# Hybrid block of mLSTM, cross-attention, neighbourhood attention, gated merging and feed-forward

A Trainium2 kernel in Tile, and a series of changes to it. Each change is traced through the code, then its result is given.

`hybrid_block` keeps 512 tokens as columns and multiplies them with weight blocks that `weights` streams in a fixed order: loads run up to three blocks ahead, those of `T4` nine, and each block is split into a high and a low F32R part one block ahead. `proj` accumulates three matmuls per 128-row slice in PSUM, and between and inside projections `step` resumes generators such as `ml_all` and `xa_all`, which issue the mixing branches piece by piece. The `sum_steps` generator builds sums of weight quarters in the DRAM tiles `wsum`, at rates listed in `SUMS`, and the `dn` products read them later. Working tiles rotate through tagged slots ("scr" has 7, "tiny" 12, "R" and "H" 4, "nab" and "E" 2), and tracked dependencies on tiles in SBUF, PSUM and DRAM order the engines and DMAs.

## The inputs

The reference program's inputs, by name, type and shape:

~~~text
x: float32 [1, 512, 1024]
mem: float32 [1, 256, 1024]
mix_norm_g: float32 [1, 1024]
w_in: float32 [1, 1024, 7184]
b_ml_igate: float32 [1, 2, 4]
b_ml_fgate: float32 [1, 2, 4]
w_ml_conv: float32 [1, 3, 1024]
b_ml_conv: float32 [1, 1024]
ml_norm_g: float32 [1, 512]
na_rpb: float32 [1, 8, 15, 31]
mem_norm_g: float32 [1, 1024]
w_mem_kv: float32 [1, 1024, 1024]
b_merge_gate: float32 [1, 3072]
w_br_ml: float32 [1, 512, 1024]
w_br_na: float32 [1, 512, 1024]
w_br_xa: float32 [1, 512, 1024]
w_out: float32 [1, 1024, 1024]
ffn_norm_g: float32 [1, 1024]
w_ffn_up: float32 [1, 1024, 5632]
w_ffn_conv: float32 [1, 3, 2816]
b_ffn_conv: float32 [1, 2816]
w_ffn_down: float32 [1, 2816, 1024]
final_norm_g: float32 [1024]
~~~

## The kernel

This version passes the check below. Parts that the changes do not touch are left out, as marked.

~~~python
import math
from contextlib import ExitStack
import numpy as np
import concourse.bass as bass
import concourse.tile as tile
from concourse import mybir
from concourse.masks import make_identity
from concourse._compat import with_exitstack
F32 = mybir.dt.float32
F32R = mybir.dt.float32r
AF = mybir.ActivationFunctionType
ALU = mybir.AluOpType
AX = mybir.AxisListType
P = 128
S = 512
D = 1024
KT = D // P
NT = S // P
M = 256
DFF = 2816
FT = DFF // P
HF = FT // 2
HB = (HF + 1) // 2
Hf = S // 2
NU = 15
WARM = 14
RM, RB = 0.7, 1.45
RATE = 1.0
EPS = 1e-6
NEG = -1e30
BW = 1088
GAP = 16
HI256 = 48
HWD, HWT = 544, 576
UNIT = 2112
ROWS, GW = 8, 64
CW = (0, 8, 24, 32)
C_ML = (128.0 ** -0.5) / 4.0
XSC = 128.0 ** -0.5
GK = math.sqrt(2.0 / math.pi) * 0.044715
GC = 1.0 / 0.044715
TMC, TMK = (272, 512, 256), (4, 2, 4)
CUTS = ((0, 128, 256, 512, 1024), (0, 1024))
VEC = {}
_o = 0
for _n, _w in (("ffn_g", 8), ("mem_g", 8), ("fin_g", 8), ("mlw", 24), ("mlb", 8),
               ("mgb", 24), ("ffw", 66), ("ffb", 22), ("mlng", 4)):
    VEC[_n] = _o
    _o += _w
NVEC = _o
SUMS = {"nak": 0.5, ("g", 0): 0.75, ("g", 2): 1.0, "out": 0.5, "ua": 0.5}
PRODUCTS = (("B11", "T3"), ("B21", "T1", "T2", "B22", "T4"))
QUARTERS = ("B11", "B12", "B21", "B22")
def block_list():
    L = []
    for i in range(4):
        L.append((("mlq", i), 1024))
    for f in range(4):
        L.append((("mlk", f), 1024))
    for c in range(3):
        for h in range(8 // TMK[c]):
            L.append((("tm", c, h), TMK[c] * TMC[c]))
    for n in ("xaq", "o", "memk", "memv", "naq", "nak"):
        for f in range(4):
            L.append(((n, f), 1024))
    for br in range(3):
        for fp in range(4):
            for f in (2 * fp, 2 * fp + 1) if br < 2 else range(8 if fp == 0 else 0):
                L.append((("g", br, f), 1024))
            L.append((("br", br, fp), 1024))
    for f in range(8):
        L.append((("out", f), 1024))
    for hh in range(2):
        for f in range(HF * hh, HF * (hh + 1)):
            L.append((("ua", f), 1024))
            L.append((("uu", f), 1024))
        for p in PRODUCTS[hh]:
            for i in range(HB):
                L.append((("dn", p, i), min(2, HF - 2 * i) * 512))
    return L
BLOCKS = block_list()
BINDEX = {}
_off = 0
for _i, (_k, _n) in enumerate(BLOCKS):
    if _k[0] == "dn":
        BINDEX[_k] = (_i, P * 1024 * _k[2], _n)
        continue
    BINDEX[_k] = (_i, _off, _n)
    _off += P * _n
QSIZE = P * 512 * HF
QCUT = (0, P * 512 * 4, P * 512 * 8, QSIZE)
QOFF = {}
# ... lines 93 to 95 left out
WTOTAL = _off
BCOLS = {n: (lambda k: P) for n in ("mlk", "o", "xaq", "memk", "naq", "nak", "g", "out", "ua", "uu")}
BCOLS.update({n: (lambda k: 512) for n in ("mlq", "memv", "dn")})
BCOLS["tm"] = lambda k: TMC[k[1]]
BCOLS["br"] = lambda k: 256
@with_exitstack
def hybrid_block(ctx, tc, xg, xT, memT, wflat, vecs, gbias, nabias, out):
    nc = tc.nc
    V, A, G, PE, SY = nc.vector, nc.scalar, nc.gpsimd, nc.tensor, nc.sync
    cp = ctx.enter_context(tc.tile_pool(name="cp", bufs=1))
    wp = ctx.enter_context(tc.tile_pool(name="wp", bufs=3))
    up = ctx.enter_context(tc.tile_pool(name="up", bufs=NU))
    sp = ctx.enter_context(tc.tile_pool(name="sp", bufs=7))
    tp = ctx.enter_context(tc.tile_pool(name="tp", bufs=2))
    mmp = ctx.enter_context(tc.tile_pool(name="mmp", bufs=4, space=bass.MemoryType.PSUM))
    atp = ctx.enter_context(tc.tile_pool(name="atp", bufs=4, space=bass.MemoryType.PSUM))
    dp = ctx.enter_context(tc.tile_pool(name="dp", bufs=1, space=bass.MemoryType.DRAM))
    uid = [0]
    def nm(s):
        uid[0] += 1
        return f"{s}_{uid[0]}"
    def unit(dt=F32):
        return up.tile([P, UNIT], dt, tag="unit", name=nm("u"))
    def scr(n=512):
        return sp.tile([P, S], F32, tag="scr", name=nm("s"))[:, :n]
    def tiny(n):
        return tp.tile([P, 32], F32, tag="tiny", name=nm("y"), bufs=12)[:, :n]
    def mmps():
        return mmp.tile([P, 512], F32, tag="mm", name=nm("mm"))
    def atps():
        return atp.tile([P, 512], F32, tag="at", name=nm("at"))
    wsum = {(n, c): dp.tile([QCUT[c + 1] - QCUT[c]], F32, name=f"wsum_{n}_{c}") for n in ("T1", "T2", "T3", "T4") for c in range(3)}
    wide = lambda a: a.rearrange("(p n) -> p n", n=1024)
    def quarter(n, c):
        return wide(wsum[n, c] if (n, c) in wsum else wflat[QOFF[n] + QCUT[c]:QOFF[n] + QCUT[c + 1]])
    def sum_steps():
        for d, n, m in (("T3", "B12", "B22"), ("T1", "B11", "B12"), ("T2", "T1", "B22"), ("T4", "T2", "B21")):
            for i in range(6):
                after = yield
                c = i % 3
                mark = G.tensor_copy(tiny(1), after[:, 0:1].bitcast(F32)).ins
# ... lines 137 to 144 left out
    def sum_step(rate, ws):
        nsum[0] += rate
        if nsum[0] >= 1:
            nsum[0] -= 1
            try:
                sums.send(ws[0][1])
            except StopIteration:
                pass
    raws, split = {}, {}
    RAW_AHEAD, SPLIT_AHEAD = 3, 1
    st = {"raw": 0, "split": 0}
    def emit_raw(i):
        key, n = BLOCKS[i]
        _, off, _ = BINDEX[key]
        if key[:2] == ("dn", "T4"):
            c = key[2] // 2
            src = wsum["T4", c][off - QCUT[c]:off - QCUT[c] + P * n].rearrange("(p n) -> p n", p=P)
            raws[i] = r0[2 * key[2]:2 * key[2] + n // S]
            for j, r in enumerate(raws[i]):
                SY.dma_start(r, src[:, j * S:(j + 1) * S])
            return
        r = wp.tile([P, BW], F32, tag="raw", name=nm("wr"), bufs=3)
        raws[i] = r
        if i < 2:
            return [(r[:, a:b], wflat[off + P * a:off + P * b].rearrange("(p n) -> p n", p=P))
                    for a, b in zip(CUTS[i], CUTS[i][1:])]
        src = wflat
        if key[0] == "dn":
            c = key[2] // 2
            src, off = (wsum[key[1], c], off - QCUT[c]) if (key[1], c) in wsum else (wflat, QOFF[key[1]] + off)
        SY.dma_start(r[:, :n], src[off:off + P * n].rearrange("(p n) -> p n", p=P))
    def halves(i):
        n, c = BLOCKS[i][1], BCOLS[BLOCKS[i][0][0]](BLOCKS[i][0])
        k = n // c
        k0 = k if n <= HWD else (k + 1) // 2
        return c, [(0, k0)] + ([(k0, k)] if k0 < k else [])
    lw = []
    def lastw(k):
        if not lw:
            lw.extend(unit(F32R) for _ in range(3))
        q = slice(k % 2 * 1024, k % 2 * 1024 + 512)
        return lw[k // 2][:, q], lw[k // 2][:, q.start + 512:q.stop + 512]
    def emit_split(i):
        key, n = BLOCKS[i]
        r = raws.pop(i)
        c, hs = halves(i)
        split[i] = []
        for a, b in hs:
            m = (b - a) * c
            if key[:2] == ("dn", "T4") and key[2] >= 3:
                h, l = lastw(2 * (key[2] - 3) + a)
            else:
                h = wp.tile([P, HWT], F32R, tag="hi", name=nm("wh"), bufs=4)
                l = wp.tile([P, HWT], F32R, tag="lo", name=nm("wl"), bufs=4)
                if key[:2] == ("tm", 2):
                    h = h[:, HI256:]
            for u, v in ((0, P), (P, 2 * P), (2 * P, m)) if i == 0 and a == 0 else ((0, m),):
                src = r[a] if key[:2] == ("dn", "T4") else r[:, a * c + u:a * c + v]
                if i == 0 and u == 0:
                    st["wh1"] = V.tensor_copy(h[:, u:v], src).ins
                else:
                    st["hi"] = A.activation(h[:, u:v], src, AF.Copy).ins
                st["lo"] = V.tensor_tensor(l[:, u:v], src, h[:, u:v].bitcast(F32), op=ALU.subtract).ins
            for k in range(a, b):
                q = slice((k - a) * c, (k - a + 1) * c)
                split[i].append((h[:, q], l[:, q]))
    def weights(key):
        i, _, n = BINDEX[key]
        while st["raw"] <= min(i + RAW_AHEAD, len(BLOCKS) - 1):
            if st["raw"] not in raws:
                emit_raw(st["raw"])
            st["raw"] += 1
        if key[:2] in (("dn", "T2"), ("dn", "B22")):
            k = key[2] - 3 + (0 if key[1] == "T2" else HB)
            if 0 <= k < HB:
                emit_raw(BINDEX["dn", "T4", k][0])
        while st["split"] <= min(i + SPLIT_AHEAD, len(BLOCKS) - 1):
            emit_split(st["split"])
            st["split"] += 1
        return split.pop(i)
    def mm3(ps, lh, ll, rh, rl, start, stop):
        PE.matmul(ps, lh, rh, start=start, stop=False)
        PE.matmul(ps, lh, rl, start=False, stop=False)
        st["mm"] = PE.matmul(ps, ll, rh, start=False, stop=stop).ins
    def split_act(h, l, src, scale=1.0):
        A.activation(h, src, AF.Copy, scale=scale)
        V.scalar_tensor_tensor(l, src, scale, h.bitcast(F32), op0=ALU.mult, op1=ALU.subtract)
    vec = cp.tile([P, NVEC], F32, name="vec")
    gb = cp.tile([P, 16], F32, name="gbf")
    def vcol(name, i):
        o = VEC[name] + i
        return vec[:, o:o + 1]
    xk = []
    def load_x(k):
        if k < KT:
            t = scr()
            SY.dma_start(t, xT[k])
            xk.append(t)
    one = nc.const_aps.tensor(1.0, [P, 256], mybir.dt.bfloat16)
# ... lines 244 to 246 left out
    xgt = cp.tile([P, KT + S], F32, name="xgt")
    xk.append(xgt[:, KT:])
    xgc = KT + S // 2
    w0, w1 = emit_raw(0), emit_raw(1)
    st["raw"] = 2
    A.dma_start(*w0[0])
    SY.dma_start(xgt[:, :xgc], xg[:P * xgc].rearrange("(p n) -> p n", p=P))
    SY.dma_start(xgt[:, xgc:], xg[P * xgc:].rearrange("(p n) -> p n", p=P))
    A.dma_start(*w0[1])
    SY.dma_start(*w0[2])
    wk = unit()[:, :2 * P]
    koff = BINDEX[("mlk", 0)][1]
    SY.dma_start(wk.rearrange("p (f n) -> p f n", f=2),
                 wflat[koff:koff + 2 * P * D].rearrange("(f p n) -> p f n", f=2, p=P)[:, :, :P])
    load_x(1)
    SY.dma_start(*w0[3])
    load_x(2)
    SY.dma_start(*w1[0])
    load_x(3)
    A.activation(cp.tile([P, 2], F32, name="first"), nc.const_aps.tensor(1.0, [P, 2], F32), AF.Tanh)
    SY.dma_start(vec, vecs)
    cp.tile([P, GAP], F32, name="gap")
    ident = cp.tile([P, P], F32, name="ident")
    make_identity(nc, ident)
    ones = cp.tile([P, P], F32, name="ones")
    G.memset(ones, 1.0)
    onesr = cp.tile([P, P], F32R, name="onesr")
    G.memset(onesr.bitcast(F32), 1.0)
    nhalf = cp.tile([P, 16], F32, name="nhalf")
    G.memset(nhalf, -0.5)
    msk = []
    for d in range(2):
        sgn = 1 if d == 0 else -1
        m = cp.tile([P, P], F32, name=f"msk{d}")
# ... lines 281 to 285 left out
    for i in range(2):
        t = cp.tile([P, 514], F32, name=f"pad{i}")
# ... lines 288 to 290 left out
    mgbh = cp.tile([P, 24], F32, name="mgbh")
    V.tensor_scalar(mgbh, vec[:, VEC["mgb"]:VEC["mgb"] + 24], 0.5, None, op0=ALU.mult)
    ngh = cp.tile([P, 4], F32, name="ngh")
    V.tensor_scalar(ngh, vec[:, VEC["mlng"]:VEC["mlng"] + 4], 0.5, None, op0=ALU.mult)
    def two_parts(acc, ntok):
        h, l = [sp.tile([P, S], F32R, tag="scr", name=nm("s"))[:, :ntok] for _ in range(2)]
        A.activation(h, acc, AF.Copy)
        V.tensor_tensor(l, acc, h.bitcast(F32), op=ALU.subtract)
        return h, l
    def square_sums(parts, ntok):
        ps = atps()
        for i in range(2):
            st["mm"] = PE.matmul(ps[:, :ntok], onesr, parts[i], start=i == 0, stop=i == 1).ins
        return ps
    def rstd_cols(ps, ntok, tag, n=D):
# ... lines 306 to 310 left out
        col = cp.tile([P, nt], F32, name=f"rc_{tag}")
        st["pool"] = G.tensor_tensor(col, v, nhalf[:, :nt], op=ALU.pow).ins
        return col
    def rstd_wide(ps, ntok, tag, n=D):
        v, y = scr(ntok), scr(ntok)
        rb = cp.tile([P, ntok], F32, name=f"rb_{tag}", tag=f"rb{ntok}", bufs=1)
        A.activation(v, ps[:, :ntok], AF.Ln, scale=1.0 / n)
        A.activation(y, v, AF.Exp, scale=-0.5)
        V.scalar_tensor_tensor(v, ps[:, :ntok], -0.5 / n, y, op0=ALU.mult, op1=ALU.mult)
        V.tensor_tensor(v, v, y, op=ALU.mult)
        V.scalar_tensor_tensor(rb, v, 1.5, y, op0=ALU.add, op1=ALU.mult)
        return rb
    def row_parts(col, ntok):
        nt = ntok // P
        ch, cl = tp.tile([P, 32], F32R, tag="tiny", name=nm("y"), bufs=12)[:, :nt], tiny(nt)
# ... lines 326 to 328 left out
        for c in (ch.bitcast(F32), cl):
            dg = sp.tile([P, S], F32R, tag="scr", name=nm("s"))[:, :ntok]
            for t in range(nt):
                V.tensor_scalar(dg[:, t * P:(t + 1) * P], ident, c[:, t:t + 1], None, op0=ALU.mult)
            dgs.append(dg)
        return dgs
    def rstd_row(col, ntok, tag):
        dgs = row_parts(col, ntok)
        pb = atps()
        for n, dg in enumerate(dgs):
            PE.matmul(pb[:, :ntok], onesr, dg, start=n == 0, stop=n == 1)
        rb = cp.tile([P, ntok], F32, name=f"rb_{tag}", tag=f"rb{ntok}", bufs=1)
        A.activation(rb, pb[:, :ntok], AF.Copy)
        return rb
    hx = [unit(F32R) for _ in range(4)]
    XH = [hx[k // 4 * 2][:, (k % 4) * S:(k % 4 + 1) * S] for k in range(KT)]
    XL = [hx[k // 4 * 2 + 1][:, (k % 4) * S:(k % 4 + 1) * S] for k in range(KT)]
    acc = cp.tile([P, S], F32, name="acc_x", tag="acc", bufs=1)
    ps_q = [mmps() for _ in range(4)]
    ps_k = [atps() for _ in range(2)]
    def x_part(k):
        g = xgt[:, k:k + 1]
        if k == 1:
            high = A.activation(XH[k], xk[k], AF.Copy, scale=g).ins
            with tc.issue_after(st["wh1"]):
                V.scalar_tensor_tensor(XL[k], xk[k], g, XH[k].bitcast(F32), op0=ALU.mult, op1=ALU.subtract)
        elif k > 0:
            split_act(XH[k], XL[k], xk[k], g)
        if k == 0:
            ha, hb = slice(0, S // 2), slice(S // 2, S)
            A.activation(XH[0][:, ha], xk[0][:, ha], AF.Copy, scale=g)
            A.activation(XH[0][:, hb], xk[0][:, hb], AF.Copy, scale=g)
        elif k == 1:
            with tc.issue_after(high):
# ... lines 363 to 368 left out
    def x_low(h):
        V.scalar_tensor_tensor(XL[0][:, h], xk[0][:, h], xgt[:, 0:1], XH[0][:, h].bitcast(F32), op0=ALU.mult, op1=ALU.subtract)
# ... lines 371 to 379 left out
    def flush():
        while late:
            late.pop(0)()
    def proj(key, XHs, XLs, n=S, at={}, ps=None):
        ws = weights(key)
        if (key[0], key[1]) in SUMS or key[0] in SUMS:
            sum_step(SUMS.get(key[0]) or SUMS[key[:2]], ws)
        k0 = 0 if ps is None else 1
        if ps is None:
            ps = mmps()
        for k in range(k0, KT):
            mm3(ps[:, :n], ws[k][0], ws[k][1], XHs[k], XLs[k], k == 0, k == KT - 1)
            if k == 1:
                flush()
            if k in at:
                at[k]()
        return ps
# ... lines 397 to 442 left out
    def silu2(dst, sl, c):
        th = scr()
        A.activation(th, c, AF.Tanh, scale=0.5)
        V.scalar_tensor_tensor(dst[:, sl], th, 1.0, c, op0=ALU.add, op1=ALU.mult)
# ... lines 447 to 453 left out
    MH = [mh_u[:, k * M:(k + 1) * M] for k in range(KT)]
    ML = [ml_u[:, k * M:(k + 1) * M] for k in range(KT)]
    macc = cp.tile([P, M], F32, name="acc_m")
    def mem_part(kp):
        t = scr()
        SY.dma_start(t.rearrange("p (k m) -> p k m", k=2), memT[:, 2 * kp:2 * kp + 2, :])
        sq = scr()
        A.activation(sq, t, AF.Square)
        for i in range(2):
            k = 2 * kp + i
            split_act(MH[k], ML[k], t[:, i * M:(i + 1) * M], vcol("mem_g", k))
            if k == 0:
                V.scalar_tensor_tensor(macc, sq[:, :M], EPS * D / P, sq[:, M:2 * M], op0=ALU.add, op1=ALU.add)
            elif k > 1:
                V.tensor_tensor(macc, macc, sq[:, i * M:(i + 1) * M], op=ALU.add)
    def turned(x, src, dst, o=0):
        def band(a):
            if a == 0:
                V.transpose(x, src)
            SY.dma_start(dst[:, o + 32 * a:o + 32 * a + 32].rearrange("(b i) j -> i b j", i=32),
                         x[32 * a:32 * a + 32].rearrange("i (b j) -> i b j", j=32))
        return [lambda a=a: band(a) for a in range(4)]
    kt_d = [dp.tile([S, P], F32, name=f"kt_d{f}") for f in range(4)]
    def turn_keys(f):
        with tc.issue_after(st["lo"]):
            for band in turned(tp.tile([P, S], F32, tag="H", name=nm("kx"), bufs=4), kT[:, f * S:(f + 1) * S], kt_d[f]):
                band()
    Gt = cp.tile([P, NT, 16], F32, name="Gt")
# ... lines 482 to 484 left out
    nav_d = dp.tile([S, 1024], F32R, name="nav_d")
    for c in range(3):
# ... lines 487 to 498 left out
        for t in range(NT):
# ... lines 500 to 506 left out
            if c > 0:
                nv = sp.tile([P, S], F32R, tag="scr", name=nm("nv"))[:, :512]
# ... lines 509 to 526 left out
    def ml_prep():
# ... lines 528 to 549 left out
        lf = cp.tile([P, 32], F32, name="lf")
        V.scalar_tensor_tensor(lf, p, -2.0, mn, op0=ALU.mult, op1=ALU.add)
        yield
        lfc = cp.tile([P, NT, 100], F32, name="lfc")
# ... lines 554 to 567 left out
        on = tp.tile([P, 2 * M], F32, tag="nab", name=nm("on"))
# ... lines 569 to 573 left out
        cu = tp.tile([P, 2 * M], F32, tag="nab", name=nm("cu"))
# ... lines 575 to 581 left out
        rd = dp.tile([2, 4, S], F32, name="rd")
# ... lines 583 to 593 left out
        em = cp.tile([P, NT, 36], F32, name="em")
        mc = cp.tile([P, NT, 36], F32, name="mc")
# ... lines 596 to 598 left out
        def spread():
# ... lines 600 to 603 left out
            tot = cp.tile([P, 4, 2, 4], F32, name="tot")
            V.tensor_copy(tot.rearrange("p t d h -> p (t d h)"), pt[:, :32])
            mh = cp.tile([P, 4, 2, 4], F32, name="mh")
            V.tensor_copy(mh.rearrange("p t d h -> p (t d h)"), pt[:, 64:96])
            V.tensor_tensor(tot, tot, mh, op=ALU.subtract)
            bi = cp.tile([P, 2, 4, 4], F32, name="bi")
            rq = cp.tile([P, 2, 4, 4], F32, name="rq")
            ex = cp.tile([P, 72], F32, name="ex")
# ... lines 612 to 624 left out
    def ml_all():
        yield from ml_prep()
        rd, em = ml["rd"], ml["em"]
        def load_R(h):
            R = []
            for d in range(2):
                t = tp.tile([P, S], F32, tag="R", name=nm("R"), bufs=4)
                SY.dma_start(t, rd[d, h].partition_broadcast(P))
                R.append(t)
            return R
# ... lines 635 to 644 left out
            def weigh():
                for d in range(2):
                    st["dve"] = V.tensor_tensor(w[d], va[:, d:d + 3, h, 0:129],
                                                ml["wt"][:, d, d:d + 3, h:h + 1].to_broadcast([P, 3, 129]), op=ALU.mult).ins
# ... lines 649 to 667 left out
        ring = [t[:, 2 * i:2 * i + 2, :] for t in [tp.tile([P, 4, P], F32, tag="E", name=nm("E")) for _ in range(2)] for i in range(2)]
        nblock = [0]
        def scores(h, J, R, ops, H):
            w = ops[1]
            rq = ml["rq"]
            js, hs = slice(J * P, (J + 1) * P), slice(h * S + J * P, h * S + (J + 1) * P)
            E = ring[nblock[0] % 4]
            nblock[0] += 1
            ps = atps()
            ds = [d for d in range(2) if 0 <= J - 1 + 2 * d < NT]
            f, l = ds[0], ds[-1] + 1
            PE.matmul(ps[:, 260:388], qT[:, hs], kT[:, hs], start=True, stop=True)
            for d in ds:
                PE.matmul(ps[:, 130 * d:130 * d + 129], qT[:, hs], w[d][:, J - 1 + d, :129], start=True, stop=True)
            for d in range(2):
                with tc.issue_after(st["act"]):
                    A.activation(E[:, d, :], R[d][:, js], AF.Exp, bias=rq[:, d, J, h:h + 1])
            pd = ps[:, 128:259:130] if l - f == 2 else ps[:, 128 + 130 * f:129 + 130 * f]
            i = 12 * f + (J - 1 + f) * 4 + h
            e2 = ml["ec"][:, i:i + 17:16] if l - f == 2 else ml["ec"][:, i:i + 1]
            dn, it, rs, rd_ = tiny(2), tiny(2), tiny(2), tiny(2)
            V.tensor_tensor(it[:, f:l], pd, e2, op=ALU.mult)
            for d in range(2):
                V.tensor_tensor_reduce(E[:, d, :], ps[:, 260:388], E[:, d, :], 1.0, it[:, d:d + 1] if d in ds else 0.0,
                                       ALU.mult, ALU.add, accum_out=dn[:, d:d + 1])
            emv = em[:, J, :].rearrange("p (a b) -> p a b", b=4)
            V.scalar_tensor_tensor(rs, dn, -1.0, emv[:, 0:9:8, h], op0=ALU.mult, op1=ALU.max)
            V.tensor_tensor(rs, rs, dn, op=ALU.max)
            V.reciprocal(rs, rs)
            V.tensor_tensor(rd_[:, f:l], rs[:, f:l], e2, op=ALU.mult)
            A.activation(E[:, 0, :], E[:, 0, :], AF.Copy, scale=rs[:, 0:1])
            V.scalar_tensor_tensor(E[:, 0, :], E[:, 1, :], rs[:, 1:2], E[:, 0, :], op0=ALU.mult, op1=ALU.add)
            src = {0: ps[:, 0:P], 1: ps[:, 130:130 + P]}
            A.activation(H[:, js], src[f], AF.Copy, scale=rd_[:, f:f + 1])
            if l - f == 2:
                V.scalar_tensor_tensor(H[:, js], src[1], rd_[:, 1:2], H[:, js], op0=ALU.mult, op1=ALU.add)
            return E
        def turn_E(E):
            ps = atps()
            PE.transpose(ps[:, :P], E[:, 0, :], ident)
            A.activation(E[:, 1, :], ps[:, :P], AF.Copy)
        def values(h, J, E, H, ss):
            js = slice(J * P, (J + 1) * P)
            ps = atps()
            PE.matmul(ps[:, :P], E[:, 1, :], va[:, J, h, 0:128], start=True, stop=True)
            V.tensor_tensor(H[:, js], H[:, js], ps[:, :P], op=ALU.add)
            sq = scr(128)
            A.activation(sq, H[:, js], AF.Square, accum_out=ss[:, J:J + 1])
# ... lines 716 to 723 left out
        def turn_y(h, H):
            x = tp.tile([P, S], F32, tag="H", name=nm("yx"), bufs=4)
            V.transpose(x, H)
            yv = y_d[h].rearrange("(b i) (J a j) -> a i J b j", i=32, a=4, j=32)
            def bands(*aa):
                for a in aa:
                    SY.dma_start(yv[a], x[32 * a:32 * a + 32].rearrange("i (J b j) -> i J b j", J=4, b=4))
            return bands
        def fetch_y(h):
            t = scr()
            SY.dma_start(t, y_d[h])
            return t
        def emit_y(h, H, pt=None):
            if pt is None:
                pt = atps()
# ... lines 739 to 748 left out
        y_d = [dp.tile([P, S], F32, name=f"y_d{h}") for h in range(3)]
        pipe, clock = [], [0]
        waiting = {}
        def due():
            clock[0] += 1
            for fn in waiting.pop(clock[0], ()):
                fn()
        def at(n, fn):
            waiting.setdefault(clock[0] + n, []).append(fn)
        def finish_head(h, H, ss):
# ... lines 759 to 765 left out
            at(4, lambda: box.update(t=fetch_y(h)))
            at(5, lambda: emit_y(h, None, box["t"]))
        def block(h, J, R, ops, H, ss):
            E = scores(h, J, R, ops, H)
            at(2, lambda: turn_E(E))
            at(3, lambda: (values(h, J, E, H, ss), finish_head(h, H, ss) if J == 3 else None))
        R, ops = load_R(0), operands(0)
        yield
        yield
        for h in range(4):
            due()
            states(h, *ops)
            mask(R)
            yield
            H = tp.tile([P, S], F32, tag="H", name=nm("H"), bufs=4)
            ss = tiny(4)
            for J in range(NT):
                due()
                block(h, J, R, ops, H, ss)
                if J == 3 and h < 3:
                    R, ops = load_R(h + 1), operands(h + 1)
                yield
        while waiting:
            due()
            yield
    def na_all(nq, nk, vw0, yh, yl):
        QZ = [[tp.tile([P, S], F32R, tag="H", name=nm("QZ"), bufs=4) for _ in range(2)] for _ in range(2)]
# ... lines 793 to 795 left out
        def prep(hp):
            qn = nq[:, hp * S:(hp + 1) * S]
            kn = nk[:, hp * S:(hp + 1) * S]
            QL = QZ[hp % 2]
            QS, KS = [], []
            for e in range(2):
                own, oth = slice(64 * e, 64 * e + 64), slice(64 - 64 * e, 128 - 64 * e)
                q2 = tp.tile([P, S], F32R, tag="R", name=nm("QS"), bufs=4)
                k2 = tp.tile([P, S], F32R, tag="R", name=nm("KS"), bufs=4)
                A.activation(q2[own], qn[own], AF.Copy)
                A.activation(k2[own], kn[own], AF.Copy)
                A.activation(q2[oth], qn[own], AF.Copy)
                V.tensor_tensor(k2[oth], kn[own], k2[own].bitcast(F32), op=ALU.subtract)
                V.tensor_tensor(QL[e][own], qn[own], q2[own].bitcast(F32), op=ALU.subtract)
                QS.append(q2)
                KS.append(k2.rearrange("p (r w) -> p r w", r=ROWS))
            return QS, KS, QL
        def bias_tile(i):
            bt = tp.tile([P, 2 * M], F32, tag="nab", name=nm("nab"))
            SY.dma_start(bt, nabias[i // 2, i % 2])
            return bt
        def scores(i, ops, bt):
            QS, KS, QL = ops
            e, bp = (i // 2) % 2, i % 2
            ps = atps()
            sm = scr()
            mx = tiny(2)
            for j in range(2):
                b = 2 * bp + j
                bs = slice(b * P, (b + 1) * P)
                ks = KS[e][:, :, CW[b]:CW[b] + 32]
                PE.matmul(ps[:, j * M:(j + 1) * M], QS[e][:, bs], ks, start=True, stop=False)
                PE.matmul(ps[:, j * M:(j + 1) * M], QL[e][:, bs], ks, start=False, stop=True)
            smv = sm.rearrange("p (a b) -> p a b", a=2)
            for j in range(2):
                js = slice(j * M, (j + 1) * M)
                V.tensor_tensor_reduce(smv[:, j, :], ps[:, js], bt[:, js], 1.0, 2.0 * NEG, ALU.add, ALU.max,
                                       accum_out=mx[:, j:j + 1])
            V.tensor_scalar(mx, mx, -1.0, None, op0=ALU.mult)
            su = tiny(2)
            for j in range(2):
                A.activation(smv[:, j, :], smv[:, j, :], AF.Exp, bias=mx[:, j:j + 1], accum_out=su[:, j:j + 1])
            V.reciprocal(su, su)
            for j in range(2):
                A.activation(smv[:, j, :], smv[:, j, :], AF.Copy, scale=su[:, j:j + 1])
            return sm
        def transposes(i, sm):
            pt = atps()
            for j in range(4):
                PE.transpose(pt[:, j * P:(j + 1) * P], sm[:, j * P:(j + 1) * P], ident)
            pp = []
            for bl in range(2):
                w = tp.tile([P, 4, P], F32R, tag="E", name=nm("w")).rearrange("p a b -> p (a b)")
                wv = w[:, :512].rearrange("p (k x q) -> p k x q", k=2, x=2)
                src = pt[:, bl * 256:(bl + 1) * 256].rearrange("p (k q) -> p k q", k=2)
                A.activation(wv[:, :, 0, :], src, AF.Copy)
                V.tensor_tensor(wv[:, :, 1, :], src, wv[:, :, 0, :].bitcast(F32), op=ALU.subtract)
                pp.append(w)
            return pp
        def values(i, pp, vw):
            e, bp = (i // 2) % 2, i % 2
            py = atps()
            for bl in range(2):
                for hf in range(2):
                    c = (2 * (2 * bp + bl) + hf) * 256 + e * P
                    PE.matmul(py[:, bl * 256:(bl + 1) * 256], vw[:, c:c + P], pp[bl][:, hf * 256:(hf + 1) * 256],
                              start=hf == 0, stop=hf == 1)
            return py
        def store(i, py):
# ... lines 865 to 884 left out
        vws = {0: vw0}
        yield
        for t in range(n + 2):
            if t < n:
                nb = bias_tile(t + 1) if t + 1 < n else None
                sms[t] = scores(t, ops, bt)
                bt = nb
                if t % 4 == 3 and t + 1 < n:
                    ops = prep((t + 1) // 4)
            i = t - 2
            if 0 <= i:
                if i % 4 == 0 and i + 4 < n:
                    vws[i // 4 + 1] = load_vwin(i // 4 + 1)
                store(i, values(i, pts.pop(i), vws[i // 4]))
            i = t - 1
            if 0 <= i < n:
                pts[i] = transposes(i, sms.pop(i))
            yield
    def xa_all(xq, mk, mv, yh, yl):
        rt = lambda: tp.tile([P, S], F32R, tag="R", name=nm("X"), bufs=4)
        vv = lambda a: a.rearrange("p (m c) -> p m c", m=2)
        def prep(h):
            q, k = (rt(), rt()), rt()
            split_act(q[0], q[1], xq[:, h * S:(h + 1) * S])
            k = (k[:, :M], k[:, M:])
            split_act(k[0], k[1], mk[:, h * M:(h + 1) * M])
            return q, k
        def prep_v(h):
            v = rt()
            v = (v[:, :M], v[:, M:])
            split_act(vv(v[0]), vv(v[1]), vv(mv)[:, :, h * P:(h + 1) * P])
            return v
        def scores(tq, q, k):
            ps = atps()
            for i in range(2):
                t = 2 * tq + i
                tsl = slice(t * P, (t + 1) * P)
                mm3(ps[:, i * M:(i + 1) * M], q[0][:, tsl], q[1][:, tsl], k[0], k[1], True, True)
            mx = tiny(2)
            psv = ps.rearrange("p (a b) -> p a b", a=2)
            V.tensor_reduce(mx, psv, axis=AX.X, op=ALU.max, negate=True)
            V.tensor_scalar(mx, mx, XSC, None, op0=ALU.mult)
            sm = scr()
            su = tiny(2)
            for i in range(2):
                A.activation(sm[:, i * M:(i + 1) * M], psv[:, i, :], AF.Exp, scale=XSC, bias=mx[:, i:i + 1],
                             accum_out=su[:, i:i + 1])
            V.reciprocal(su, su)
            for i in range(2):
                V.tensor_scalar(sm[:, i * M:(i + 1) * M], sm[:, i * M:(i + 1) * M], su[:, i:i + 1], None, op0=ALU.mult)
            return sm
        def transposes(tq, sm, pT):
            pt = atps()
            for i in range(2):
                for hf in range(2):
                    PE.transpose(pt[:, (2 * hf + i) * P:(2 * hf + i + 1) * P],
                                 sm[:, i * M + hf * P:i * M + (hf + 1) * P], ident)
            for hf in range(2):
                ms = slice(tq * M, (tq + 1) * M)
                split_act(pT[hf][0][:, ms], pT[hf][1][:, ms], pt[:, hf * M:(hf + 1) * M])
        def values(h, v, pT):
            py = atps()
            for hf in range(2):
                vs = slice(hf * P, (hf + 1) * P)
                mm3(py, v[0][:, vs], v[1][:, vs], pT[hf][0], pT[hf][1], hf == 0, hf == 1)
            hs = slice(h * S, (h + 1) * S)
            split_act(yh[:, hs], yl[:, hs], py)
        q, k = prep(0)
        yield
        prev = None
        for h in range(4):
            sm = [scores(tq, q, k) for tq in range(2)]
            if prev:
                values(h - 1, *prev)
            yield
            v = prep_v(h)
            pT = [[sp.tile([P, S], F32R, tag="scr", name=nm("s"))[:, :S] for _ in range(2)] for _ in range(2)]
            for tq in range(2):
                transposes(tq, sm[tq], pT)
            prev = (v, pT)
            if h < 3:
                q, k = prep(h + 1)
            yield
        values(3, *prev)
        yield
    gens = []
    quota = [0.0]
    def step(n=1):
        quota[0] += n
        while quota[0] >= 1 and gens:
            try:
                next(gens[0])
                quota[0] -= 1
            except StopIteration:
                gens.pop(0)
        if not gens:
            quota[0] = 0.0
    yml = []
    so = []
    gens.append(ml_all())
    xq = unit()
    for f in range(4):
        ps = proj(("xaq", f), XH, XL, at={3: lambda: step(RB / 2)})
        V.tensor_tensor(xq[:, f * S:(f + 1) * S], ps, rb, op=ALU.mult)
        mem_part(f)
        step(RB / 2)
    for f in range(4):
        ps = proj(("o", f), XH, XL, at={3: lambda: step(RB / 2)})
        t = scr()
        V.tensor_tensor(t, ps, rb, op=ALU.mult)
        if f == 0:
            so.append(unit())
        A.activation(so[0][:, f * S:(f + 1) * S], t, AF.Tanh, scale=0.5)
        if f == 0:
            msum = two_parts(macc, M)
        if f == 1:
            with tc.issue_after(st["mm"]):
                mps = square_sums(msum, M)
            mrb, mrc = rstd_wide(mps, M, "m"), rstd_cols(mps, M, "m")
# ... lines 1004 to 1019 left out
    for t in range(2):
        A.activation(mv[:, t * 512:(t + 1) * 512], pss[t], AF.Copy, scale=mrc[:, t:t + 1])
    nq, nk = unit(), unit()
    rv = lambda a: a.rearrange("p (r b c) -> p b r c", r=ROWS, b=4)
    for f in range(4):
        ps = proj(("naq", f), XH, XL, at={3: lambda: step(RB / 2)})
        V.tensor_tensor(nq[:, f * S:(f + 1) * S].rearrange("p (b r c) -> p b r c", r=ROWS, b=4), rv(ps), rv(rb),
                        op=ALU.mult)
        step(RB / 2)
    for f in range(4):
        ps = proj(("nak", f), XH, XL, at={3: lambda: step(RB / 2)})
        V.scalar_tensor_tensor(nk[:, f * S:(f + 1) * S], ps, 0.125, rb, op0=ALU.mult, op1=ALU.mult)
        step(RB / 2)
    mg = []
# ... lines 1034 to 1036 left out
    def drain(names):
        while any(g.__name__ in names for g in gens):
            step(1)
    for br in range(3):
# ... lines 1041 to 1048 left out
        def gate(f, t):
            ps = proj(("g", br, f), XH, XL, at={} if br else {3: lambda: step(RATE / 2)})
            V.tensor_tensor(t, ps, rb, op=ALU.mult)
            A.activation(t, t, AF.Tanh, scale=0.5, bias=mgbh[:, gi * 8 + f:gi * 8 + f + 1])
            step(1 if br else RATE / 2)
            return t
# ... lines 1055 to 1057 left out
        for fp in range(4):
            tg = tgs[2 * fp:2 * fp + 2] if br == 2 else [gate(2 * fp + i, scr()) for i in range(2)]
            drain(tags[br])
            if br == fp == 0:
                gens.append(xa_all(xq, mk, mv, *ys[1]))
                step(1)
            if br == 0 and not mg:
                mg.extend([unit(), unit()])
            yh, yl = ys[br]
# ... lines 1067 to 1080 left out
    GH = [mhu[k // 4 * 2][:, (k % 4) * S:(k % 4 + 1) * S] for k in range(KT)]
    GL = [mhu[k // 4 * 2 + 1][:, (k % 4) * S:(k % 4 + 1) * S] for k in range(KT)]
    for k in range(KT):
        split_act(GH[k], GL[k], mgv(k), 0.5)
    x2u = [unit(), unit()]
    x2 = [x2u[f // 4][:, (f % 4) * S:(f % 4 + 1) * S] for f in range(KT)]
    h2 = [unit(F32R) for _ in range(4)]
    HH = [h2[k // 4 * 2][:, (k % 4) * S:(k % 4 + 1) * S] for k in range(KT)]
    HL = [h2[k // 4 * 2 + 1][:, (k % 4) * S:(k % 4 + 1) * S] for k in range(KT)]
    acc2 = cp.tile([P, S], F32, name="acc_2", tag="acc", bufs=1)
    xrs = {}
    C = [unit(), unit()]
    c_d = dp.tile([S, D], F32, name="c_d")
    turns = []
    def turn(n):
        for _ in range(n):
            if turns:
                turns.pop(0)()
    def load_residual(f):
        xrs[f] = scr()
        SY.dma_start(xrs[f], xT[f])
    for f in range(KT):
        if f == 0:
# ... lines 1104 to 1107 left out
        V.tensor_tensor(x2[f], ps, xrs[f], op=ALU.add)
        split_act(HH[f], HL[f], x2[f], vcol("ffn_g", f))
        if f == 0:
            A.activation(acc2, x2[f], AF.Square)
# ... lines 1112 to 1115 left out
        if f > 1:
            turn(1)
        turns += turned(C[f // 4][:, (f % 4) * S:(f % 4 + 1) * S], x2[f], c_d, f * P)
    def cv(t, f):
        o = t % 2 * D + f * S
        return C[t // 2][:, o:o + S]
    def fetch(t):
        SY.dma_start(C[t // 2][:, t % 2 * D:(t % 2 + 1) * D], c_d[t * P:(t + 1) * P, :])
    pieces = [("R", 4), ("H", 4), ("nab", 2), ("E", 1)]
    r0 = [tp.tile([P, S], F32, tag=tag, name=nm("r"), **({} if n < 4 else {"bufs": 4})) for tag, k in pieces for n in [k] for _ in range(k)]
    one_, two_ = slice(0, Hf), slice(Hf, S)
    def parts():
        us = [unit(F32R) for _ in range(3)]
        at = lambda i: us[i // 8][:, i % 8 * Hf:(i % 8 + 1) * Hf]
        return [at(2 * k) for k in range(HF)], [at(2 * k + 1) for k in range(HF)], us
    def product(name, ab, banks, first, hold=0, then={}, ends=None):
        ah, al, _ = ab
        ws = []
        for i in range(HB):
            ws += weights(("dn", name, i))
            if i == 0:
                flush()
            with tc.issue_after(st["lo"]), tc.issue_after(st["hi"]):
                for g in then.get(i, ()):
                    g()
            for k in range(2 * i, len(ws)):
                for t in range(2):
                    if k < HF - hold or t == 0:
                        tile_mm(ah[k], al[k], ws[k], banks[t], t, first and k == 0)
        for n, (bank, c) in enumerate(ends or []):
            for k in range(HF - hold, HF):
                tile_mm(ah[k], al[k], [w[:, c] for w in ws[k]], bank, 1, n > 0 and k == HF - hold)
# ... lines 1148 to 1150 left out
    def tile_mm(ah, al, w, bank, t, start):
        ts = slice(t * P, (t + 1) * P)
        PE.matmul(bank, ah[:, ts], w[0], start=start, stop=False, skip_group_check=True)
        PE.matmul(bank, ah[:, ts], w[1], start=False, stop=False, skip_group_check=True)
        st["mm"] = PE.matmul(bank, al[:, ts], w[0], start=False, stop=True, skip_group_check=True).ins
    def gather(banks, a, f, op):
        for t in range(2):
            c = cv(2 * a + t, f)
            V.tensor_tensor(c, c, banks[t], op=op)
    sv = cp.tile([P, 3 * NT], F32, name="sv")
    ss = [sv[:, 2 * t:2 * t + 2] for t in range(NT)]
    def squares(src, t, f):
        sq = scr(src.shape[-1])
        return A.activation(sq, src, AF.Square, scale=D ** -0.5, accum_out=ss[t][:, f:f + 1]).ins
    def ready(f, *ts):
        for t in ts:
            squares(cv(t, f), t, f)
    def early(t, f):
        v = sv[:, 2 * NT + t:2 * NT + t + 1]
        V.tensor_scalar(v, ss[t][:, f:f + 1], EPS, None, op0=ALU.add)
        return v
    def power(t, v, f):
        col = tiny(1)
        V.tensor_tensor(col, ss[t][:, f:f + 1], v, op=ALU.add)
        G.tensor_tensor(col, col, nhalf[:, :1], op=ALU.pow)
        return col
    def scaled(t, f, col, dst=None):
        dst = cv(t, f) if dst is None else dst
        V.scalar_tensor_tensor(dst, cv(t, f), col, gfin[:, f * S:(f + 1) * S], op0=ALU.mult, op1=ALU.mult)
    def finish(t, v):
        col = power(t, v, 1)
        for f in range(2):
            scaled(t, f, col)
        SY.dma_start(out[t * P:(t + 1) * P, :], C[t // 2][:, t % 2 * D:(t % 2 + 1) * D])
    def split_half(ab, j, src, eng=V):
        A.activation(ab[0][j], src, AF.Copy)
        eng.tensor_tensor(ab[1][j], src, ab[0][j].bitcast(F32), op=ALU.subtract)
    def slices(ab, src, cols, i0, eng=V):
        d = {}
        for j in range(HF):
            d.setdefault(min(i0 + j // 2, HB - 1), []).append(lambda j=j: split_half(ab, j, src[j][:, cols], eng))
        return d
    def also(d, i, *fs):
        d.setdefault(i, []).extend(fs)
        return d
# ... lines 1196 to 1225 left out
            def conved(f=f, pa=pa, cell=cell):
                cell["c"] = conv(pa, rb2, "ffw", "ffb", f, FT)
# ... lines 1228 to 1284 left out
    def last_residual():
        PE.matmul(pieces[0][0], ident, cv(3, 0)[:, one_], start=False, stop=False, skip_group_check=True)
    def last_half():
        PE.matmul(pieces[1][0], ident, cv(3, 0)[:, two_], start=False, stop=False, skip_group_check=True)
# ... lines 1289 to 1321 left out
def _tiles(a):
    return a.reshape(-1, P, a.shape[1]).transpose(1, 0, 2)
# ... lines 1324 to 1406 left out
def kernel(**inputs):
# ... lines 1408 to 1412 left out
    args = {k: nc.dram_tensor(k, v.shape, mybir.dt.from_np(v.dtype), kind="ExternalInput").ap() for k, v in arrays.items()}
    out = nc.dram_tensor("out", (S, D), F32, kind="ExternalOutput").ap()
# ... lines 1415 to 1419 left out
~~~

## The check

Each version is built for the chip and then run in the instruction-level simulator with its race detector on. The run must end, and the outputs must be finite and agree with the reference within bounds. A version can fail by a data race (a PSUM bank conflict among them), a semaphore race, a deadlock, NaN or inf, wrong values, a read of memory that it has not written, or a refusal by the build. The simulator fills memory that was never written with NaN and refuses most reads of bytes that still belong to an earlier tile. Tile gives a tile its slot at its first write; tiles of one tag take their slots in the order in which the code first writes them, while other ready work may be reordered; a deadlock over slots is found when the kernel is built.

## Change 1, to the kernel above

~~~diff
--- before.py
+++ after.py
@@ -985,7 +985,13 @@
     xq = unit()
     for f in range(4):
         ps = proj(("xaq", f), XH, XL, at={3: lambda: step(RB / 2)})
-        V.tensor_tensor(xq[:, f * S:(f + 1) * S], ps, rb, op=ALU.mult)
+        if f < 2:
+            for c in (0, M):
+                turn = lambda r: r[:, c:c + M].rearrange("p (a t j) -> p t a j", a=4, t=2)
+                V.tensor_tensor(xq[:, f * S + c:f * S + c + M].rearrange("p (t a j) -> p t a j", a=4, t=2), turn(ps), turn(rb),
+                                op=ALU.mult)
+        else:
+            V.tensor_tensor(xq[:, f * S:(f + 1) * S], ps, rb, op=ALU.mult)
         mem_part(f)
         step(RB / 2)
     for f in range(4):
~~~

For the first two `xaq` heads, the single multiply of `ps` by `rb` into `xq` becomes two multiplies per head that store each half's columns in a rearranged order. Two things are to be checked: whether the `turn` views of `ps` and `rb` pair each column with its own scale, and whether the query order in `xq` is back to token order when `values` fills `yh` and `yl`.

`turn` reads `r[:, c:c + M]` as `p (a t j)` with `a=4, t=2`, so `j` counts 32, and the destination is laid out as `p (t a j)`. Column `128t + 32a + j` of a half of `xq` therefore receives token `64a + 32t + j`. `ps` and `rb` pass through the same view, and the lambda is called inside the iteration that sets `c`, so each column meets its own scale.

`scores` takes queries by `tsl = slice(t * P, (t + 1) * P)`. `transposes` writes tile `i` of half `tq` to columns `256tq + 128i` onward of `pT`, and `values` sends `py` straight to `yh[:, hs]` and `yl[:, hs]`. Each of these keeps the column order of `xq`.

Column 32 of head 0 (`t` 0, `a` 1, `j` 0) then holds the attention of token 64. Only blocks with `a = 3t` keep their place, 2 of 8 in each half, so 192 of 256 columns belong to another token. Heads 2 and 3 stay in token order, so one column of `yh` combines different tokens across its heads, and the output values are wrong.

Verdict: it gives wrong values.

Result: the version gave wrong values.

~~~text
output 0 (1, 512, 1024): relative error 6.836e-01 (under 2e-2 is asked for); farthest at (0, 165, 391): 0.789222002029419 for -3.1321957111358643
~~~

## Change 2, to the kernel above

~~~diff
--- before.py
+++ after.py
@@ -156,13 +156,6 @@
     def emit_raw(i):
         key, n = BLOCKS[i]
         _, off, _ = BINDEX[key]
-        if key[:2] == ("dn", "T4"):
-            c = key[2] // 2
-            src = wsum["T4", c][off - QCUT[c]:off - QCUT[c] + P * n].rearrange("(p n) -> p n", p=P)
-            raws[i] = r0[2 * key[2]:2 * key[2] + n // S]
-            for j, r in enumerate(raws[i]):
-                SY.dma_start(r, src[:, j * S:(j + 1) * S])
-            return
         r = wp.tile([P, BW], F32, tag="raw", name=nm("wr"), bufs=3)
         raws[i] = r
         if i < 2:
@@ -199,7 +192,7 @@
                 if key[:2] == ("tm", 2):
                     h = h[:, HI256:]
             for u, v in ((0, P), (P, 2 * P), (2 * P, m)) if i == 0 and a == 0 else ((0, m),):
-                src = r[a] if key[:2] == ("dn", "T4") else r[:, a * c + u:a * c + v]
+                src = r[:, a * c + u:a * c + v]
                 if i == 0 and u == 0:
                     st["wh1"] = V.tensor_copy(h[:, u:v], src).ins
                 else:
@@ -211,13 +204,8 @@
     def weights(key):
         i, _, n = BINDEX[key]
         while st["raw"] <= min(i + RAW_AHEAD, len(BLOCKS) - 1):
-            if st["raw"] not in raws:
-                emit_raw(st["raw"])
+            emit_raw(st["raw"])
             st["raw"] += 1
-        if key[:2] in (("dn", "T2"), ("dn", "B22")):
-            k = key[2] - 3 + (0 if key[1] == "T2" else HB)
-            if 0 <= k < HB:
-                emit_raw(BINDEX["dn", "T4", k][0])
         while st["split"] <= min(i + SPLIT_AHEAD, len(BLOCKS) - 1):
             emit_split(st["split"])
             st["split"] += 1
@@ -914,7 +902,7 @@
             v = (v[:, :M], v[:, M:])
             split_act(vv(v[0]), vv(v[1]), vv(mv)[:, :, h * P:(h + 1) * P])
             return v
-        def scores(tq, q, k):
+        def scores(tq, q, k, turned):
             ps = atps()
             for i in range(2):
                 t = 2 * tq + i
@@ -925,13 +913,14 @@
             V.tensor_reduce(mx, psv, axis=AX.X, op=ALU.max, negate=True)
             V.tensor_scalar(mx, mx, XSC, None, op0=ALU.mult)
             sm = scr()
+            smv = [sm.rearrange("p (b t j) -> p t b j", b=8, t=2)[:, i] if turned else sm[:, i * M:(i + 1) * M] for i in range(2)]
             su = tiny(2)
             for i in range(2):
-                A.activation(sm[:, i * M:(i + 1) * M], psv[:, i, :], AF.Exp, scale=XSC, bias=mx[:, i:i + 1],
+                A.activation(smv[i], psv[:, i, :].rearrange("p (b j) -> p b j", b=8) if turned else psv[:, i, :], AF.Exp, scale=XSC, bias=mx[:, i:i + 1],
                              accum_out=su[:, i:i + 1])
             V.reciprocal(su, su)
             for i in range(2):
-                V.tensor_scalar(sm[:, i * M:(i + 1) * M], sm[:, i * M:(i + 1) * M], su[:, i:i + 1], None, op0=ALU.mult)
+                V.tensor_scalar(smv[i], smv[i], su[:, i:i + 1], None, op0=ALU.mult)
             return sm
         def transposes(tq, sm, pT):
             pt = atps()
@@ -949,23 +938,56 @@
                 mm3(py, v[0][:, vs], v[1][:, vs], pT[hf][0], pT[hf][1], hf == 0, hf == 1)
             hs = slice(h * S, (h + 1) * S)
             split_act(yh[:, hs], yl[:, hs], py)
+        p_d = [dp.tile([2 * P, S], F32, name=f"p_d{h}") for h in range(2)]
+        def turn_p(h, sm):
+            for tq in range(2):
+                x = tp.tile([P, 2 * M], F32, tag="nab", name=nm("px"))
+                V.transpose(x, sm[tq])
+                SY.dma_start(p_d[h][tq * P:(tq + 1) * P, :], x)
+        def fetch_p(h):
+            dv = p_d[h].rearrange("(q a i) (b t j) -> b i (q a) (t j)", q=2, a=4, b=8, t=2)
+            ls = [tp.tile([P, 4, P], F32, tag="E", name=nm("pl")).rearrange("p a b -> p (a b)") for _ in range(2)]
+            def part(hf):
+                for b in range(4):
+                    SY.dma_start(ls[hf][32 * b:32 * b + 32].rearrange("i (a t) -> i a t", a=8), dv[4 * hf + b])
+            return ls, part
+        def pairs():
+            return [[sp.tile([P, S], F32R, tag="scr", name=nm("s"))[:, :S] for _ in range(2)] for _ in range(2)]
+        def split_p(ls):
+            pT = pairs()
+            for hf in range(2):
+                split_act(pT[hf][0], pT[hf][1], ls[hf])
+            return pT
         q, k = prep(0)
         yield
-        prev = None
+        prev, loads = None, {}
         for h in range(4):
-            sm = [scores(tq, q, k) for tq in range(2)]
-            if prev:
-                values(h - 1, *prev)
+            sm = [scores(tq, q, k, h < 2) for tq in range(2)]
+            if h < 2:
+                turn_p(h, sm)
+            if h == 3:
+                values(2, *prev)
             yield
-            v = prep_v(h)
-            pT = [[sp.tile([P, S], F32R, tag="scr", name=nm("s"))[:, :S] for _ in range(2)] for _ in range(2)]
-            for tq in range(2):
-                transposes(tq, sm[tq], pT)
-            prev = (v, pT)
+            if h == 2:
+                p0 = split_p(loads.pop(0))
+            if h in (1, 2):
+                loads[h - 1], more = fetch_p(h - 1)
+                more(0)
+                more(1)
+            if h >= 2:
+                v, pT = prep_v(h), pairs()
+                for tq in range(2):
+                    transposes(tq, sm[tq], pT)
+                prev = (v, pT)
+            if h == 2:
+                values(0, prep_v(0), p0)
             if h < 3:
                 q, k = prep(h + 1)
             yield
         values(3, *prev)
+        turned = (prep_v(1), split_p(loads.pop(1)))
+        yield
+        values(1, *turned)
         yield
     gens = []
     quota = [0.0]
@@ -985,7 +1007,13 @@
     xq = unit()
     for f in range(4):
         ps = proj(("xaq", f), XH, XL, at={3: lambda: step(RB / 2)})
-        V.tensor_tensor(xq[:, f * S:(f + 1) * S], ps, rb, op=ALU.mult)
+        if f < 2:
+            for c in (0, M):
+                turn = lambda r: r[:, c:c + M].rearrange("p (a t j) -> p t a j", a=4, t=2)
+                V.tensor_tensor(xq[:, f * S + c:f * S + c + M].rearrange("p (t a j) -> p t a j", a=4, t=2), turn(ps), turn(rb),
+                                op=ALU.mult)
+        else:
+            V.tensor_tensor(xq[:, f * S:(f + 1) * S], ps, rb, op=ALU.mult)
         mem_part(f)
         step(RB / 2)
     for f in range(4):
~~~

Cross-attention heads 0 and 1 now transpose probabilities through DRAM buffers `p_d`, with `xq` reordered to match, and the `T4` weight blocks load through the "raw" tiles instead of `r0`. Two things are to be checked: whether `turn_p` and `fetch_p` return each probability to its token's column of `pT`, and whether seven "scr" slots suffice while `sm`, `p0` and `pairs()` overlap at head 2.

`xq` column `128i + 32a + j` of half `tq` holds that half's token `64a + 32i + j`, and `smv` puts key `32b + k` of tile `i` in column `64b + 32i + k` of `sm`. The Trainium skill's page "VectorE: DVE Perf Modes" says the transpose works on separate 32×32 blocks, so row `32a + k`, column `64b + 32i + j` of `x` is that token's probability for key `32b + k`. `fetch_p` moves block `4 * hf + b` to partitions `32b` onward of `ls[hf]` and column `256tq + 64a + 32i + j`: key by token, as `values` expects. Each `fetch_p` follows its head's `turn_p`, and `p_d` is tracked. A `T4` block has at most 1024 columns, within the 1088 of a "raw" tile, and `emit_raw` still takes it from `wsum`.

At head 2, `sm` holds two "scr" slots and `p0` takes four, so at most one is left for `pT`, and none while `gate` tiles hold slots. `sm` is released by eight `PE.transpose` calls, `p0` by six matmuls of `values(0, prep_v(0), p0)`. These write "at" tiles: two `pt` and one `py`, of four. `prep_v(0)` needs an "R" slot, which `q` or `k` gives back after `scores`. No release needs a later "scr" tile, so the waiting tiles of `p0` and `pT` get slots.

Verdict: it passes the check.

Result: the version passed the check.

## Change 3, to the kernel above

~~~diff
--- before.py
+++ after.py
@@ -211,13 +211,8 @@
     def weights(key):
         i, _, n = BINDEX[key]
         while st["raw"] <= min(i + RAW_AHEAD, len(BLOCKS) - 1):
-            if st["raw"] not in raws:
-                emit_raw(st["raw"])
+            emit_raw(st["raw"])
             st["raw"] += 1
-        if key[:2] in (("dn", "T2"), ("dn", "B22")):
-            k = key[2] - 3 + (0 if key[1] == "T2" else HB)
-            if 0 <= k < HB:
-                emit_raw(BINDEX["dn", "T4", k][0])
         while st["split"] <= min(i + SPLIT_AHEAD, len(BLOCKS) - 1):
             emit_split(st["split"])
             st["split"] += 1
~~~

The early loads of the `T4` blocks during `T2` and `B22` are removed, so `weights` issues its raw loads in block order, `RAW_AHEAD` blocks ahead. Two things are to be checked: whether each `T4` block is loaded into its `r0` tiles once and before `emit_split` pops it from `raws`, and whether the slots behind `r0` can be taken without a deadlock.

`emit_raw(st["raw"])` runs once per value of a counter that only grows, so each `T4` block is loaded once. `weights` runs that loop to `i + RAW_AHEAD`, three blocks ahead, before the split loop goes to `i + SPLIT_AHEAD`, one ahead. With `HB` 6, `T4` block 0 is loaded at `("dn", "B22", 3)` and popped at `("dn", "B22", 5)`. Blocks 0 to 4 use pairs of `r0` and block 5 uses `r0[10:11]`, which is eleven tiles for `HF` 11.

`r0` asks for 4 "R", 4 "H", 2 "nab" and 1 "E" tiles, and those tags have 4, 4, 2 and 2 slots, so no `r0` tile waits for another. Their earlier tenants are tiles of the branch code, such as `R`, `H`, `QS` and the `nab` bias tiles, whose readers take no `dn` weights.

The loads also need `wsum["T4", c]`. The rates give 2 + 6 + 8 + 4 + 10.5 = 30.5 units for 24 sum steps by the last `ua` block, which precedes `B21`. Neither wait leads back to a `T4` load, so no circle forms.

Verdict: it passes the check.

Result: the version passed the check.

## Change 4, on top of change 2

~~~diff
--- before.py
+++ after.py
@@ -920,7 +920,7 @@
                              accum_out=su[:, i:i + 1])
             V.reciprocal(su, su)
             for i in range(2):
-                V.tensor_scalar(smv[i], smv[i], su[:, i:i + 1], None, op0=ALU.mult)
+                V.tensor_scalar(sm[:, i * M:(i + 1) * M], sm[:, i * M:(i + 1) * M], su[:, i:i + 1], None, op0=ALU.mult)
             return sm
         def transposes(tq, sm, pT):
             pt = atps()
~~~

In the cross-attention `scores`, the multiply by the reciprocal sums `su` now addresses `sm` as two contiguous halves for every head instead of through the `smv` views. Two things are to be checked: whether every column of `sm` is scaled by the sum of its own token tile when `turned` is set, and whether both multiplies together cover each element of `sm` exactly once before `turn_p` reads it.

For heads 0 and 1, `smv[i]` is `sm.rearrange("p (b t j) -> p t b j", b=8, t=2)[:, i]`, so the Exp of query tile `i` writes columns `64b + 32i + j`, and `accum_out=su[:, i:i + 1]` sums exactly those. The multiply now takes columns `i * M` to `(i + 1) * M`, that is `b` 0 to 3 for `su[:, 0:1]` and `b` 4 to 7 for `su[:, 1:2]`, each with both tiles inside. Columns 32 to 63 belong to tile 1 and are scaled by tile 0's reciprocal; columns 256 to 287 belong to tile 0 and get tile 1's.

The two multiplies cover columns 0 to 255 and 256 to 511, so every element is scaled once, and `turn_p` reads `sm` after both. Coverage and order hold; the factor does not.

On one partition the two tiles are different tokens with their own `mx` and `su`. Each token of heads 0 and 1 has 128 of its 256 keys divided by another token's sum, so its weights no longer add to one. `turn_p`, `fetch_p` and `values` carry them into `yh` and `yl`, and the output is wrong.

Verdict: it gives wrong values.

Result: the version gave wrong values.

~~~text
output 0 (1, 512, 1024): relative error 1.800e-01 (under 2e-2 is asked for); farthest at (0, 271, 278): 0.09994944930076599 for -1.3811542987823486
~~~

## Change 5, to the kernel above

This one passes the check and is taken as given; later changes start from it.

~~~diff
--- before.py
+++ after.py
@@ -26,6 +26,7 @@
 WARM = 14
 RM, RB = 0.7, 1.45
 RATE = 1.0
+TURNED = 3
 EPS = 1e-6
 NEG = -1e30
 BW = 1088
@@ -48,7 +49,7 @@
     VEC[_n] = _o
     _o += _w
 NVEC = _o
-SUMS = {"nak": 0.5, ("g", 0): 0.75, ("g", 2): 1.0, "out": 0.5, "ua": 0.5}
+SUMS = {"nak": 0.5, ("g", 2): 1.0, "out": 0.5, "ua": 0.5}
 PRODUCTS = (("B11", "T3"), ("B21", "T1", "T2", "B22", "T4"))
 QUARTERS = ("B11", "B12", "B21", "B22")
 def block_list():
@@ -914,7 +915,7 @@
             v = (v[:, :M], v[:, M:])
             split_act(vv(v[0]), vv(v[1]), vv(mv)[:, :, h * P:(h + 1) * P])
             return v
-        def scores(tq, q, k):
+        def scores(tq, q, k, turned):
             ps = atps()
             for i in range(2):
                 t = 2 * tq + i
@@ -925,13 +926,14 @@
             V.tensor_reduce(mx, psv, axis=AX.X, op=ALU.max, negate=True)
             V.tensor_scalar(mx, mx, XSC, None, op0=ALU.mult)
             sm = scr()
+            smv = [sm.rearrange("p (b t j) -> p t b j", b=8, t=2)[:, i] if turned else sm[:, i * M:(i + 1) * M] for i in range(2)]
             su = tiny(2)
             for i in range(2):
-                A.activation(sm[:, i * M:(i + 1) * M], psv[:, i, :], AF.Exp, scale=XSC, bias=mx[:, i:i + 1],
+                A.activation(smv[i], psv[:, i, :].rearrange("p (b j) -> p b j", b=8) if turned else psv[:, i, :], AF.Exp, scale=XSC, bias=mx[:, i:i + 1],
                              accum_out=su[:, i:i + 1])
             V.reciprocal(su, su)
             for i in range(2):
-                V.tensor_scalar(sm[:, i * M:(i + 1) * M], sm[:, i * M:(i + 1) * M], su[:, i:i + 1], None, op0=ALU.mult)
+                V.tensor_scalar(smv[i], smv[i], su[:, i:i + 1], None, op0=ALU.mult)
             return sm
         def transposes(tq, sm, pT):
             pt = atps()
@@ -949,23 +951,53 @@
                 mm3(py, v[0][:, vs], v[1][:, vs], pT[hf][0], pT[hf][1], hf == 0, hf == 1)
             hs = slice(h * S, (h + 1) * S)
             split_act(yh[:, hs], yl[:, hs], py)
+        p_d = [dp.tile([2 * P, S], F32, name=f"p_d{h}") for h in range(TURNED)]
+        def turn_p(h, sm):
+            for c in range(2):
+                x = tp.tile([P, 2 * M], F32, tag="nab", name=nm("px"))
+                for tq in range(2):
+                    V.transpose(x.rearrange("p (b q r) -> p b q r", b=4, q=2)[:, :, tq], sm[tq][:, c * M:(c + 1) * M])
+                SY.dma_start(p_d[h][c * P:(c + 1) * P, :], x)
+        def fetch_p(h):
+            dv = p_d[h].rearrange("(c a i) (b t) -> c b i a t", c=2, a=4, b=4)
+            ls = [tp.tile([P, 4, P], F32, tag="E", name=nm("pl")) for _ in range(2)]
+            for c in range(2):
+                for b in range(4):
+                    SY.dma_start(ls[c][32 * b:32 * b + 32], dv[c, b])
+            return [t.rearrange("p a b -> p (a b)") for t in ls]
+        def pairs():
+            return [[sp.tile([P, S], F32R, tag="scr", name=nm("s"))[:, :S] for _ in range(2)] for _ in range(2)]
+        def split_p(ls):
+            pT = pairs()
+            for hf in range(2):
+                split_act(pT[hf][0], pT[hf][1], ls[hf])
+            return pT
         q, k = prep(0)
         yield
-        prev = None
         for h in range(4):
-            sm = [scores(tq, q, k) for tq in range(2)]
-            if prev:
-                values(h - 1, *prev)
+            sm = [scores(tq, q, k, h < TURNED) for tq in range(2)]
+            if h < TURNED:
+                turn_p(h, sm)
+            if h == 3:
+                values(0, *part)
             yield
-            v = prep_v(h)
-            pT = [[sp.tile([P, S], F32R, tag="scr", name=nm("s"))[:, :S] for _ in range(2)] for _ in range(2)]
-            for tq in range(2):
-                transposes(tq, sm[tq], pT)
-            prev = (v, pT)
+            if h >= 2:
+                part = (prep_v(h - 2), split_p(ls))
+            if h >= 1:
+                ls = fetch_p(h - 1)
             if h < 3:
                 q, k = prep(h + 1)
+            else:
+                v, pT = prep_v(3), pairs()
+                for tq in range(2):
+                    transposes(tq, sm[tq], pT)
             yield
-        values(3, *prev)
+        values(1, *part)
+        yield
+        values(3, v, pT)
+        part = (prep_v(2), split_p(ls))
+        yield
+        values(2, *part)
         yield
     gens = []
     quota = [0.0]
@@ -985,7 +1017,12 @@
     xq = unit()
     for f in range(4):
         ps = proj(("xaq", f), XH, XL, at={3: lambda: step(RB / 2)})
-        V.tensor_tensor(xq[:, f * S:(f + 1) * S], ps, rb, op=ALU.mult)
+        xo = xq[:, f * S:(f + 1) * S]
+        if f < TURNED:
+            turn = lambda r: r.rearrange("p (a t j) -> p t a j", a=4, t=4)
+            V.tensor_tensor(xo.rearrange("p (t a j) -> p t a j", a=4, t=4), turn(ps), turn(rb), op=ALU.mult)
+        else:
+            V.tensor_tensor(xo, ps, rb, op=ALU.mult)
         mem_part(f)
         step(RB / 2)
     for f in range(4):
~~~

## Change 6, on top of change 5

~~~diff
--- before.py
+++ after.py
@@ -49,7 +49,7 @@
     VEC[_n] = _o
     _o += _w
 NVEC = _o
-SUMS = {"nak": 0.5, ("g", 2): 1.0, "out": 0.5, "ua": 0.5}
+SUMS = {"nak": 0.5, ("g", 0): 0.75, ("g", 2): 1.0, "out": 0.5, "ua": 0.5}
 PRODUCTS = (("B11", "T3"), ("B21", "T1", "T2", "B22", "T4"))
 QUARTERS = ("B11", "B12", "B21", "B22")
 def block_list():
~~~

The `("g", 0)` entry returns to `SUMS` at rate 0.75, so weight-sum steps also run during the first branch's gate projections. Two things are to be checked: whether the "tiny" tiles that the added steps write can take slots in code order beside those of `xa_all`, and whether each step's `wsum` inputs are complete when it reads them under the earlier schedule.

Each step writes a "tiny" tile, `mark = G.tensor_copy(tiny(1), after[:, 0:1].bitcast(F32)).ins`, with `after` being `ws[0][1]`, a low part that `emit_split` makes from a weight load. The copy needs nothing from `xa_all`. `proj` calls `sum_step` before its matmuls, while `step` runs at `k` 3 or after `proj`, so no step falls inside a `scores` call. The `mx` and `su` of that call, four tiles per head, have their last readers earlier in the code than the next step's tile. The Exp that reads `mx` waits for the `su` of its own call, and no reader there waits for a later step's tile, so 12 "tiny" slots are enough and follow code order.

The generator makes `T3`, `T1`, `T2`, `T4` in that order, six steps each. `T3` and `T1` read quarters of `wflat`, a kernel input. `T2` reads `T1`, whose steps 7 to 12 precede steps 13 to 18, and `T4` reads `T2` in steps 19 to 21. The rate moves these in time and leaves their sequence alone, and the tracked dependencies on `wsum` make each read wait for the writes before it.

The units reach 8 after `("g", 0)`, 16 after `("g", 2)`, 20 after `out` and 24 at `("ua", 8)`, before any `dn` load of a sum. Further sends end in the caught `StopIteration`.

Verdict: it passes the check.

Result: the version passed the check.
